# A change to a kernel

A Trainium2 kernel in Tile for eight cores. Each change is traced through the code before it is run; then its result is given, and at the end why.

## The inputs

From the reference program:

~~~python
D_MODEL = 2048
BATCH = 1
SEQ = 256
DEPTH = 1
EPS = 1e-6
N_BRANCH = 3
BRANCH_WIDTH = D_MODEL // 4
SGU_GROUPS = 8
SGU_GROUP_DIM = BRANCH_WIDTH // SGU_GROUPS
SGU_CHUNK = 128
MOBA_HEADS = 8
MOBA_HEAD_DIM = BRANCH_WIDTH // MOBA_HEADS
MOBA_BLOCK = 256
MOBA_TOPK = 3
MOBA_QBLOCK = 64
POOL_WINDOWS = (2, 4, 8, 16)
POOL_GROUPS = 4
POOL_GROUP_DIM = BRANCH_WIDTH // POOL_GROUPS
IN_SPLIT_POINTS = tuple(BRANCH_WIDTH * i for i in range(1, 7))
IN_WIDTH = 6 * BRANCH_WIDTH + N_BRANCH * D_MODEL
D_FF = 11 * D_MODEL // 4
CONV_WIDTH = 3
N_MOD = 6
kernel_name = "hybrid_sgu_moba_pool_block"
_first_inputs = setup_float32
_narrow_inputs = setup_float32
~~~

The reference program's inputs, by name, type and shape, before any split over the cores:

~~~text
x: bfloat16 [1, 256, 2048]
c: bfloat16 [1, 2048]
g_pre_mix: bfloat16 [1, 2048]
g_post_mix: bfloat16 [1, 2048]
g_pre_ffn: bfloat16 [1, 2048]
g_post_ffn: bfloat16 [1, 2048]
w_ada: bfloat16 [1, 2048, 12288]
b_ada: bfloat16 [1, 12288]
w_in: bfloat16 [1, 2048, 9216]
b_in: bfloat16 [1, 9216]
sgu_norm_g: bfloat16 [1, 512]
sgu_w: bfloat16 [1, 8, 128, 128]
sgu_b: bfloat16 [1, 8, 128]
pool_w: bfloat16 [1, 4, 128, 128]
pool_scale: bfloat16 [1, 512]
w_sgu_out: bfloat16 [1, 512, 2048]
w_moba_out: bfloat16 [1, 512, 2048]
w_pool_out: bfloat16 [1, 512, 2048]
w_out: bfloat16 [1, 2048, 2048]
w_up: bfloat16 [1, 2048, 11264]
w_conv: bfloat16 [1, 3, 11264]
b_conv: bfloat16 [1, 11264]
w_down: bfloat16 [1, 5632, 2048]
~~~

## The kernel

This version passes the check below.

~~~python
import ml_dtypes
import numpy as np
import concourse.bass as bass
from concourse import mybir
F32 = mybir.dt.float32
BF = mybir.dt.bfloat16
ACT = mybir.ActivationFunctionType
ALU = mybir.AluOpType
AX = mybir.AxisListType
EPS = 1e-6
ALL = ("core_a", "core_b", "hbm")
GROUPS = [list(range(8))]
def input_shard_spec():
    return {
        "w_sgu_out": (None, None, ALL),
        "w_moba_out": (None, None, ALL),
        "w_pool_out": (None, None, ALL),
        "w_out": (None, ALL, None),
        "w_down": (None, ALL, None),
        "sgu_w": (None, ALL, None, None),
        "sgu_b": (None, ALL, None),
        "sgu_norm_g": (None, ALL),
    }
def _const_tables():
    i = np.arange(128)
    ident = np.eye(128, dtype=np.float32)
    keep = (i[:, None] <= i[None, :]).astype(np.float32)
    k = np.arange(256)
    rel = k[None, :] - (128 + i[:, None])
    dist = np.where(rel <= 0, rel, -1e30).astype(np.float32)
    core = np.zeros((8, 128, 385), np.float32)
    for c in range(8):
        w = (2, 4, 8, 16)[c // 2]
        a = np.zeros((256, 256), np.float32)
        for tt in range(256):
            lo = max(tt + 1 - w, 0)
            a[lo : tt + 1, tt] = 1.0 / min(tt + 1, w)
        a -= np.eye(256, dtype=np.float32)
        core[c, :, 0:128] = a[0:128, 0:128]
        core[c, :, 128:256] = a[0:128, 128:256]
        core[c, :, 256:384] = a[128:256, 128:256]
        core[c, :, 384] = 2.0 ** -(c + 1)
    bf = ml_dtypes.bfloat16
    return ident.astype(bf), np.concatenate([keep, dist], axis=1).astype(bf), core.reshape(1024, 385).astype(bf)
def kernel(tc, ins, outs):
    nc = tc.nc
    V, S, G, T = nc.vector, nc.scalar, nc.gpsimd, nc.tensor
    ident_np, mask_np, core_np = _const_tables()
    ident_t = nc.inline_tensor(ident_np, name="own_ident_tbl")
    mask_t = nc.inline_tensor(mask_np, name="own_mask_tbl")
    core_t = nc.inline_tensor(core_np, name="own_core_tbl")
    x = ins["x"][0]
    w_ada, w_in, w_up, w_down = ins["w_ada"][0], ins["w_in"][0], ins["w_up"][0], ins["w_down"][0]
    b_in, b_ada = ins["b_in"][0], ins["b_ada"][0]
    with (
        tc.sbuf_pool(name="sb", bufs=1) as sb,
        tc.sbuf_pool(name="wk", bufs=2) as wk,
        tc.sbuf_pool(name="wr", bufs=6) as wr,
        tc.sbuf_pool(name="wf", bufs=6) as wf,
        tc.sbuf_pool(name="wc", bufs=6) as wc,
        tc.psum_pool(name="ps", bufs=8) as pp,
    ):
        def bank(shape, dt=F32, name="bank"):
            return pp.tile(shape, dt, name=name, tag="bank")
        chain = []
        def load(out, in_, window=1150000):
            d = nc.sync.dma_start(out=out, in_=in_)
            size = 2 * int(np.prod(out.shape))
            i, total = len(chain), size
            while i and total + chain[i - 1][1] <= window:
                i -= 1
                total += chain[i][1]
            if i:
                tc.add_manual_dep(
                    d.ins, chain[i - 1][0].ins.name,
                    mybir.DependencyInfo(mybir.DependencyClass.Sync, mybir.DependencyReason.DATA),
                    reason="few loads in flight",
                )
            chain.append((d, size))
            return d
        bigA = sb.tile([128, 4096], BF, name="bigA")
        bigB = sb.tile([128, 4096], BF, name="bigB")
        xg = bigA[:].rearrange("p (r f) -> p r f", r=8)
        rs = [bigA[:, 2048 * h : 2048 * h + 2048].rearrange("p (r f) -> p r f", r=8) for h in range(2)]
        y_r = [
            [bigB[:, 512 * (4 * h + b) : 512 * (4 * h + b) + 512].rearrange("p (i f) -> p i f", i=4) for b in range(3)]
            for h in range(2)
        ]
        h2g = [bigB[:, 2048 * h : 2048 * h + 2048].rearrange("p (r f) -> p r f", r=8) for h in range(2)]
        og = h2g
        modg1 = sb.tile([128, 8, 4], F32, name="modg1")
        modg2a = sb.tile([128, 8, 2], F32, name="modg2a")
        modg2b = sb.tile([128, 8, 4], F32, name="modg2b")
        modg3 = sb.tile([128, 8, 2], F32, name="modg3")
        st_r = [sb.tile([128, 8, 6], F32, name=f"st_r{h}") for h in range(2)]
        pr_r = [sb.tile([128, 8, 64], BF, name=f"pr_r{h}") for h in range(2)]
        outs_sh = [bigA, bigB, modg1, modg2a, modg2b, modg3, *st_r, *pr_r]
        wa1 = [wr.tile([128, 8, 256], BF, name=f"wa1_{i}", tag="ring") for i in range(4)]
        wb = [sb.tile([128, 8, 384], BF, name=f"wb{i}", tag=f"wb{i}") for i in range(2)]
        wgt = [[sb.tile([128, 8, 256], BF, name=f"wgt{b}{kk}", tag=f"big{2 * b + kk}") for kk in range(2)] for b in range(3)]
        wbr = [sb.tile([128, 4, 256], BF, name=f"wbr{b}") for b in range(2)]
        wpo = sb.tile([128, 4, 256], BF, name="wpo")
        wou = sb.tile([128, 2, 2048], BF, name="wou", tag="wou")
        hT = sb.tile([128, 16, 256], BF, name="hT", tag="hT")
        xo = sb.tile([128, 512], BF, name="xo")
        xres = [sb.tile([128, 256], BF, name=f"xres{h}") for h in range(2)]
        idt = sb.tile([128, 128], BF, name="idt")
        msk = sb.tile([128, 384], BF, name="msk")
        cort = sb.tile([128, 385], BF, name="cort")
        rows1 = sb.tile([128, 128], BF, name="rows1")
        rows2 = sb.tile([8, 704], BF, name="rows2")
        rows3 = sb.tile([9, 256], BF, name="rows3")
        sgw = sb.tile([128, 128], BF, name="sgw")
        plw = sb.tile([128, 4, 128], BF, name="plw")
        brow = sb.tile([1, 384], BF, name="brow")
        gbc = sb.tile([128, 64], BF, name="gbc")
        gp8 = sb.tile([8, 2, 256], BF, name="gp8")
        ident = idt[:]
        keep = msk[:, 0:128]
        dist = msk[:, 128:384]
        with tc.collective(replica_groups=GROUPS, shared_outs=[t[:] for t in outs_sh], sems=24) as cc, tc.manual_schedule():
            sem_i = [0]
            def send(pieces, dst, **pat):
                sem = cc.sems[sem_i[0]]
                sem_i[0] += 1
                total = 0
                for o, i in pieces:
                    total += cc.remote_dma_broadcast_einops(o, i, remote_sem=sem, **pat)
                cc.wait_inc(sem, total, acquire=[dst])
            def rows_of(ap):
                return ap.rearrange("(r p) -> r p", p=128)
            V.memset(rows1[:], 0.0)
            mhalf = sb.tile([128, 1], F32, name="mhalf")
            V.memset(mhalf[:], -0.5)
            ones = sb.tile([1, 128], BF, name="ones")
            V.memset(ones[:], 1.0)
            S.dma_start(out=rows1[0:16, :], in_=rows_of(ins["c"][0]))
            S.dma_start(out=rows1[16:32, :], in_=rows_of(ins["g_pre_mix"][0]))
            S.dma_start(out=rows1[32:36, :], in_=rows_of(ins["pool_scale"][0]))
            S.dma_start(out=rows1[36:37, :], in_=ins["sgu_b"][0])
            S.dma_start(out=rows1[40:56, :], in_=rows_of(ins["g_pre_ffn"][0]))
            nc.sync.dma_start(out=idt[:], in_=ident_t[:, :])
            load(wpo[:], ins["w_pool_out"][0].rearrange("(g p) n -> p g n", p=128))
            for b, nm in enumerate(("w_sgu_out", "w_moba_out")):
                load(wbr[b][:], ins[nm][0].rearrange("(p i) n -> p i n", i=4))
            pid_sp = nc.sync.partition_id()
            nc.sync.dma_start(
                out=xo[:], in_=x[bass.ds(pid_sp * 32, 32), :].rearrange("t (q f) -> (t q) f", q=4)
            )
            def load_k(t, w, kk, col, n):
                for j in range(2):
                    r0 = 1024 * kk + 512 * j
                    load(
                        t[:, 4 * j : 4 * j + 4, :],
                        w[r0 : r0 + 512, bass.ds(pid_sp * n + col, n)].rearrange("(k p) n -> p k n", p=128),
                    )
            for kk in range(2):
                for m in range(2):
                    load_k(wa1[2 * kk + m], w_ada, kk, 2048 * m, 256)
            for kk in range(2):
                load_k(wb[kk], w_in, kk, 0, 384)
            for b in range(3):
                for kk in range(2):
                    load_k(wgt[b][kk], w_in, kk, 3072 + 2048 * b, 256)
            for n in range(2):
                for k in range(2):
                    load(
                        wou[:, k, 1024 * n : 1024 * n + 1024],
                        ins["w_out"][0, 128 * k : 128 * k + 128, 1024 * n : 1024 * n + 1024],
                    )
            wa2 = []
            for m in (2, 4, 3):
                for kk in range(2):
                    t = wr.tile([128, 8, 256], BF, name=f"wa2_{m}{kk}", tag="ring")
                    load_k(t, w_ada, kk, 2048 * m, 256)
                    wa2.append(t)
            def load_ffn():
                tags = {"A2": "wb0", "B2": "wb1", "A3": "hT", "B3": "wou"}
                for i in range(4):
                    for half, nm in ((0, "A"), (1, "B")):
                        key = f"{nm}{i}"
                        wu[key] = sb.tile([128, 4, 768 - 64 * half], BF, name="wu" + key, tag=tags.get(key, "wu" + key))
                    for j in range(2):
                        for half, nm in ((0, "A"), (1, "B")):
                            r0 = 512 * i + 256 * j
                            load(
                                wu[f"{nm}{i}"][:, 2 * j : 2 * j + 2, 0:704],
                                w_up[r0 : r0 + 256, bass.ds(pid_sp * 704 + 5632 * half, 704)].rearrange(
                                    "(k p) n -> p k n", p=128
                                ),
                            )
                for i in range(6):
                    wd.append(sb.tile([128, 2048], BF, name=f"wd{i}", tag=f"big{i}"))
                load(wd[5][64:128, :], w_down[640:704, :])
                for i in range(5):
                    for n in range(2):
                        s = slice(1024 * n, 1024 * n + 1024)
                        load(wd[i][:, s], w_down[128 * i : 128 * i + 128, s])
                for kk in range(2):
                    t = wr.tile([128, 8, 256], BF, name=f"wa3_{kk}", tag="ring")
                    load_k(t, w_ada, kk, 2048 * 5, 256)
                    wa3.append(t)
            wu, wd, wa3 = {}, [], []
            pid_g = nc.gpsimd.partition_id()
            G.dma_start(out=rows3[0:6, :], in_=b_ada.rearrange("(m n) -> m n", m=6)[:, bass.ds(pid_g * 256, 256)])
            G.dma_start(
                out=rows3[6:9, :], in_=b_in[3072:9216].rearrange("(m n) -> m n", m=3)[:, bass.ds(pid_g * 256, 256)]
            )
            pid_v = nc.vector.partition_id()
            grp = sb.tile([128, 48], F32, name="grp")
            V.tensor_reduce(grp[:, 0:16], ident.rearrange("p (t q) -> p t q", q=8), AX.X, ALU.add)
            V.tensor_reduce(grp[:, 16:48], ident.rearrange("p (t q) -> p t q", q=4), AX.X, ALU.add)
            blk = sb.tile([128, 16, 8], F32, name="blk")
            blk4 = sb.tile([128, 32, 4], F32, name="blk4")
            V.tensor_scalar(
                blk4[:], grp[:, 16:48].rearrange("p (t o) -> p t o", o=1).broadcast_to([128, 32, 4]), 1.0 / 2048.0, None, ALU.mult
            )
            V.tensor_scalar(
                blk[:], grp[:, 0:16].rearrange("p (t o) -> p t o", o=1).broadcast_to([128, 16, 8]), 1.0 / 2048.0, None, ALU.mult
            )
            perm = sb.tile([128, 128], BF, name="perm")
            V.tensor_copy(perm[:].rearrange("p (t q) -> p t q", q=8), ident.rearrange("p (q t) -> p t q", q=8))
            sel = sb.tile([8, 16, 8], BF, name="sel")
            V.tensor_copy(sel[:], idt[0:8, 0:8].rearrange("p (o q) -> p o q", o=1).broadcast_to([8, 16, 8]))
            def rstd_of(var_ap, name):
                ve = wk.tile([128, 1], F32, name="ve", tag="ve_" + name)
                V.tensor_scalar(ve[:], var_ap, EPS, None, ALU.add)
                r = wk.tile([128, 1], F32, name=name, tag=name)
                G.tensor_tensor(r[:], ve[:], mhalf[:], ALU.pow)
                return r
            def token_rstd(src, name, block, width):
                junk = wk.tile([128, width], BF, name="jk", tag="jk")
                s = wk.tile([128, 1], F32, name="s", tag="s_" + name)
                S.activation(junk[:], src, ACT.Square, accum_out=s[:])
                pm = bank([128, 1])
                T.matmul(pm[:], block, s[:], start=True, stop=True)
                return rstd_of(pm[:], name)
            r = token_rstd(xo[:], "rx", blk4[:].rearrange("p t q -> p (t q)"), 512)
            xn = sb.tile([128, 512], BF, name="xn")
            V.tensor_scalar(xn[:], xo[:], r[:, 0:1], None, ALU.mult)
            px = bank([128, 4, 128], BF)
            for i in range(4):
                T.transpose(px[:, i, :], xn[:, 128 * i : 128 * i + 128], ident)
            xs = sb.tile([128, 512], BF, name="xs")
            V.tensor_copy(
                xs[:].rearrange("p (q i t) -> p q i t", q=4, i=4), px[:].rearrange("p i (t q) -> p q i t", q=4)
            )
            send([(xg, xs[:])], xg, repeat="R p f -> S p R f")
            tp = bank([128, 128], BF)
            T.transpose(tp[:], rows1[:], ident)
            vec = sb.tile([128, 56], F32, name="vec")
            V.tensor_copy(vec[:], tp[:, 0:56])
            gpre, psc, sgb, gpre2 = vec[:, 16:32], vec[:, 32:36], vec[:, 36:37], vec[:, 40:56]
            th = sb.tile([128, 16], F32, name="th")
            S.activation(th[:], vec[:, 0:16], ACT.Tanh, scale=0.5)
            cnd = sb.tile([128, 16], F32, name="cnd")
            V.scalar_tensor_tensor(cnd[:], th[:], 1.0, vec[:, 0:16], ALU.add, ALU.mult)
            cond = sb.tile([128, 16], BF, name="cond")
            V.tensor_scalar(cond[:], cnd[:], 0.5, None, ALU.mult)
            t3 = bank([128, 2, 10], BF)
            for e in range(2):
                T.transpose(t3[:, e, 0:9], rows3[:, 128 * e : 128 * e + 128], idt[0:9, 0:9])
            vec3 = sb.tile([128, 9, 2], F32, name="vec3")
            V.tensor_copy(vec3[:].rearrange("p m e -> p e m"), t3[:, :, 0:9])
            bgh = sb.tile([128, 6], F32, name="bgh")
            V.tensor_scalar(bgh[:], vec3[:, 6:9, :].rearrange("p m e -> p (m e)"), 0.5, None, ALU.mult)
            pb = [sb.tile([128, 22, 64], BF, name=f"pb{h}") for h in range(2)]
            G.dma_start(out=brow[:], in_=b_in[bass.ds(pid_g * 384, 384)].rearrange("(o n) -> o n", o=1))
            G.dma_start(out=cort[:], in_=core_t[bass.ds(pid_g * 128, 128), :])
            G.dma_start(out=gbc[:], in_=ins["sgu_norm_g"][0].rearrange("(o n) -> o n", o=1).broadcast_to([128, 64]))
            for h in range(2):
                G.memset(pb[h][:], 0.0)
            def gemv(parts, dst):
                pm = bank([128, 2 * len(parts)])
                last = (1, len(parts) - 1, 1, 7)
                for kk in range(2):
                    for i, (tiles, m) in enumerate(parts):
                        for e in range(2):
                            for k in range(8):
                                T.matmul(
                                    pm[:, 2 * i + e : 2 * i + e + 1],
                                    tiles[kk][:, k, 128 * e : 128 * e + 128],
                                    cond[:, 8 * kk + k : 8 * kk + k + 1],
                                    start=(kk, i, e, k) == (0, 0, 0, 0),
                                    stop=(kk, i, e, k) == last,
                                )
                for i, (tiles, m) in enumerate(parts):
                    V.tensor_tensor(dst[:, 2 * i : 2 * i + 2], pm[:, 2 * i : 2 * i + 2], vec3[:, m, :], ALU.add)
            ml1 = sb.tile([128, 4], F32, name="ml1")
            gemv([((wa1[0], wa1[2]), 0), ((wa1[1], wa1[3]), 1)], ml1)
            send([(modg1[:], ml1[:])], modg1[:], repeat="R p f -> S p R f")
            for n in range(3):
                G.dma_start(
                    out=(msk, sgw, plw)[n][:],
                    in_=(mask_t[:, :], ins["sgu_w"][0, 0], ins["pool_w"][0].rearrange("g (p r) d -> (g p) r d", r=4))[n],
                )
            for n in range(2):
                G.dma_start(out=gp8[:, n, :], in_=ins[("g_post_mix", "g_post_ffn")[n]][0].rearrange("(q f) -> q f", q=8))
            for h in range(2):
                G.dma_start(
                    out=xres[h][:], in_=x[bass.ds(pid_g * 16 + 128 * h, 16), :].rearrange("t (q f) -> (t q) f", q=8)
                )
            G.dma_start(
                out=rows2[0:6, :],
                in_=ins["w_conv"][0].rearrange("v (a n) -> (v a) n", a=2)[:, bass.ds(pid_g * 704, 704)],
            )
            G.dma_start(
                out=rows2[6:8, :], in_=ins["b_conv"][0].rearrange("(a n) -> a n", a=2)[:, bass.ds(pid_g * 704, 704)]
            )
            warm = bank([128, 256])
            for n in range(40):
                T.matmul(warm[:], ident, xs[:, 0:256], start=True, stop=True)
            a1 = sb.tile([128, 8, 2], F32, name="a1")
            V.scalar_tensor_tensor(
                a1[:], modg1[:, :, 2:4], 1.0, gpre.rearrange("p (r e) -> p r e", e=2), ALU.add, ALU.mult
            )
            for j in range(16):
                o = hT[:, j, :].rearrange("p (r t) -> p r t", r=8)
                i = xg[:, :, 32 * j : 32 * j + 32]
                sc, sh = a1[:, j // 2, j % 2 : j % 2 + 1], modg1[:, j // 2, j % 2 : j % 2 + 1]
                if j % 3 == 1:
                    S.activation(o, i, ACT.Identity, bias=sh, scale=sc)
                else:
                    V.tensor_scalar(o, i, sc, sh, ALU.mult, ALU.add)
            sec = [sb.tile([128, 6, 64], BF, name=f"sec{h}") for h in range(2)]
            qT = sb.tile([64, 256], BF, name="qT")
            kT = sb.tile([64, 256], BF, name="kT")
            gu_g = [sb.tile([128, 64], F32, name=f"gug{h}") for h in range(2)]
            gu_b = [sb.tile([128, 64], F32, name=f"gub{h}") for h in range(2)]
            gvv = [sb.tile([128, 2, 64], F32, name=f"gvv{h}") for h in range(2)]
            rot = (pid_v * 6) % 8
            def project(h):
                tok = slice(128 * h, 128 * h + 128)
                pt = bank([128, 384])
                for k in range(16):
                    T.matmul(pt[:], hT[:, k, tok], wb[k // 8][:, k % 8, :], start=k == 0, stop=False)
                T.matmul(pt[:], ones[:], brow[:], start=False, stop=True)
                p6 = pt[:].rearrange("p (s n) -> p s n", n=64)
                V.tensor_copy(pb[h][:, bass.ds(rot + 8, 6), :], p6)
                V.tensor_copy(pb[h][:, bass.ds(rot, 6), :], p6)
                send(
                    [(pr_r[h][:], pb[h][:, 8:16, :].rearrange("p s f -> p (s f)"))], pr_r[h][:],
                    rearrange="R p (S f) -> S p R f",
                )
            def sections(h):
                for s in (1, 0, 2, 3, 5, 4):
                    V.tensor_copy(sec[h][:, s, :], pr_r[h][:, bass.ds((pid_v + 8 * s) // 6, 1), :].rearrange("p o f -> p (o f)"))
                    if s == 1:
                        S.activation(gvv[h][:, 1, :], sec[h][:, 1, :], ACT.Gelu_apprx_tanh)
                    if s == 0:
                        S.activation(gvv[h][:, 0, :], sec[h][:, 0, :], ACT.Gelu_apprx_tanh)
            def sgu_stats(h):
                st = sb.tile([128, 6], F32, name=f"st{h}")
                V.bn_stats(st[:], gvv[h][:, 1, :])
                send([(st_r[h][:], st[:])], st_r[h][:], repeat="R p f -> S p R f")
            def sgu_gates(h):
                V.tensor_tensor(gu_g[h][:], gvv[h][:, 0, :], gbc[:], ALU.mult)
                V.tensor_scalar(gu_b[h][:], gvv[h][:, 0, :], sgb, None, ALU.mult)
            def share_y(h, b, src):
                send([(y_r[h][b], src)], y_r[h][b], repeat="R (p i) f -> S (R p) i f", sizes={"i": 4, "p": 16})
            def qk(h):
                tok = slice(128 * h, 128 * h + 128)
                pq = bank([128, 128], BF)
                T.transpose(pq[:], sec[h][:, 2:4, :].rearrange("p s n -> p (s n)"), ident)
                V.tensor_scalar(qT[:, tok], pq[0:64, :], 0.125, None, ALU.mult)
                V.tensor_copy(kT[:, tok], pq[64:128, :])
            def pool_branch(h):
                po = bank([64, 128])
                if h == 0:
                    T.matmul(po[:], sec[0][:, 5, :], cort[:, 0:128], start=True, stop=True)
                else:
                    T.matmul(po[:], sec[0][:, 5, :], cort[:, 128:256], start=True, stop=False)
                    T.matmul(po[:], sec[1][:, 5, :], cort[:, 256:384], start=False, stop=True)
                yp = sb.tile([64, 128], BF, name=f"yp{h}")
                V.tensor_copy(yp[:], po[:])
                share_y(h, 2, yp[:])
            def moba_scores(h):
                n = 128 * (h + 1)
                sc = bank([128, 256])
                T.matmul(sc[:, 0:n], qT[:, 128 * h : 128 * h + 128], kT[:, 0:n], start=True, stop=True)
                lg = wf.tile([128, 256], F32, name="lg", tag="f1k")
                V.scalar_tensor_tensor(lg[:, 0:n], dist[:, 256 - n : 256], slope[:, 0:1], sc[:, 0:n], ALU.mult, ALU.add)
                mx = wk.tile([128, 1], F32, name="mx", tag="mx")
                V.tensor_reduce(mx[:], lg[:, 0:n], AX.X, ALU.max, negate=True)
                ex = wf.tile([128, 256], F32, name="ex", tag="f1k")
                sm = wk.tile([128, 1], F32, name="sm", tag="sm")
                S.activation(ex[:, 0:n], lg[:, 0:n], ACT.Exp, bias=mx[:, 0:1], accum_out=sm[:])
                return ex, sm
            def moba_probs(h, ex, sm):
                n = 128 * (h + 1)
                ri = wk.tile([128, 1], F32, name="ri", tag="ri")
                V.reciprocal(ri[:], sm[:])
                pr = wk.tile([128, 256], BF, name="pr", tag="pr")
                V.tensor_scalar(pr[:, 0:n], ex[:, 0:n], ri[:, 0:1], None, ALU.mult)
                ptp = bank([128, 2, 128], BF)
                for a in range(h + 1):
                    T.transpose(ptp[:, a, :], pr[:, 128 * a : 128 * a + 128], ident)
                pT = wk.tile([128, 2, 128], BF, name="pT", tag="pT")
                V.tensor_copy(pT[:, 0 : h + 1, :], ptp[:, 0 : h + 1, :])
                return pT
            def moba_values(h, pT):
                ov = bank([64, 128])
                for a in range(h + 1):
                    T.matmul(ov[:], sec[a][:, 4, :], pT[:, a, :], start=a == 0, stop=a == h)
                ym = sb.tile([64, 128], BF, name=f"ym{h}")
                V.tensor_copy(ym[:], ov[:])
                share_y(h, 1, ym[:])
            def sgu_norm(h):
                mv = wk.tile([128, 2], F32, name="mv", tag="mv")
                V.bn_aggr(mv[:], st_r[h][:].rearrange("p r f -> p (r f)"))
                r = rstd_of(mv[:, 1:2], "rv")
                vn = wk.tile([128, 64], BF, name="vn", tag="vn")
                V.tensor_scalar(vn[:], gvv[h][:, 1, :], mv[:, 0:1], r[:, 0:1], ALU.subtract, ALU.mult)
                return vn
            def sgu_mix(h, vn):
                mx = bank([128, 64])
                T.matmul(mx[:], sgT[:], vn[:], start=True, stop=True)
                y1 = wk.tile([128, 64], F32, name="y1", tag="y1")
                V.tensor_tensor(y1[:], mx[:], gu_g[h][:], ALU.mult)
                y2 = wk.tile([128, 64], BF, name="y2", tag="y2")
                V.tensor_tensor(y2[:], y1[:], gu_b[h][:], ALU.add)
                return y2
            def sgu_send(h, y2):
                yt = bank([64, 128], BF)
                T.transpose(yt[:], y2[:], ident)
                ys = sb.tile([64, 128], BF, name=f"ys{h}")
                V.tensor_copy(ys[:], yt[:])
                share_y(h, 0, ys[:])
            gt = [sb.tile([128, 2, 256], BF, name=f"gt{b}") for b in range(3)]
            def gate(b, c, h0=0, nh=2):
                tok = slice(128 * h0, 128 * (h0 + nh))
                pg = bank([128, 128 * nh])
                for k in range(16):
                    T.matmul(
                        pg[:], wgt[b][k // 8][:, k % 8, 128 * c : 128 * c + 128], hT[:, k, tok], start=k == 0, stop=k == 15
                    )
                S.activation(gt[b][:, c, tok], pg[:], ACT.Tanh, bias=bgh[:, 2 * b + c : 2 * b + c + 1], scale=0.5)
            plT = sb.tile([128, 4, 128], BF, name="plT")
            wpp = sb.tile([128, 4, 256], BF, name="wpp")
            sgT = sb.tile([128, 128], BF, name="sgT")
            slope = sb.tile([128, 1], F32, name="slope")
            def sgu_weights():
                tq = bank([128, 128], BF)
                T.transpose(tq[:], sgw[:], ident)
                V.tensor_tensor(sgT[:], tq[:], keep, ALU.mult)
            def pool_transposes():
                tl = bank([128, 4, 128], BF)
                for i in range(4):
                    T.transpose(tl[:, i, :], plw[:, i, :], ident)
                V.tensor_copy(plT[:], tl[:])
                for g in range(4):
                    G.tensor_scalar(wpo[:, g, :], wpo[:, g, :], psc[:, g : g + 1], None, ALU.mult)
            def pool_weights():
                for i2 in range(2):
                    pw = bank([128, 2, 256])
                    for i in range(2):
                        for g in range(4):
                            T.matmul(
                                pw[32 * g : 32 * g + 32, i, :],
                                plT[:, 2 * i2 + i, 32 * g : 32 * g + 32],
                                wpo[:, g, :],
                                start=True,
                                stop=True,
                                tile_position=(0, 32 * g),
                            )
                    S.copy(wpp[:, 2 * i2 : 2 * i2 + 2, :], pw[:])
            def merge(h):
                tok = slice(128 * h, 128 * h + 128)
                parts = []
                for b, w in enumerate((wbr[0], wbr[1], wpp)):
                    pb_ = bank([128, 2, 128])
                    for c in range(2):
                        for i in range(4):
                            T.matmul(
                                pb_[:, c, :], w[:, i, 128 * c : 128 * c + 128], y_r[h][b][:, i, :], start=i == 0, stop=i == 3
                            )
                    t = wf.tile([128, 2, 128], F32, name=f"mg{b}", tag="f1k")
                    V.scalar_tensor_tensor(t[:], gt[b][:, :, tok], 1.0, pb_[:], ALU.add, ALU.mult)
                    parts.append(t)
                V.tensor_tensor(parts[0][:], parts[0][:], parts[1][:], ALU.add)
                mg = wk.tile([128, 2, 128], BF, name="mg", tag="mg")
                V.tensor_tensor(mg[:], parts[0][:], parts[2][:], ALU.add)
                return mg
            def partial_out(h, lhs, rhs, nk, scale, between=()):
                sbp = wk.tile([128, 2048], BF, name="sbp", tag="sbp")
                sem = cc.sems[sem_i[0]]
                sem_i[0] += 1
                total = 0
                for n in range(4):
                    po = bank([128, 512])
                    for k in range(nk):
                        T.matmul(po[:], lhs(k), rhs(k, n), start=k == 0, stop=k == nk - 1)
                    o = sbp[:, 512 * n : 512 * n + 512]
                    if n % 2:
                        V.tensor_scalar(o, po[:], scale, None, ALU.mult)
                    else:
                        S.activation(o, po[:], ACT.Copy, scale=scale)
                    total += cc.remote_dma_broadcast_einops(
                        rs[h][32 * n : 32 * n + 32], o, remote_sem=sem,
                        rearrange="R (S t) (q f) -> S (q t) R f", sizes={"t": 16, "q": 2},
                    )
                    if n < len(between):
                        between[n]()
                cc.wait_inc(sem, total, acquire=[rs[h]])
            def w_out_half(h, mg):
                partial_out(h, lambda k: mg[:, k, :], lambda k, n: wou[:, k, 512 * n : 512 * n + 512], 2, 0.5)
            def spread(src, name):
                mb = wk.tile([128, 2, 16, 8], BF, name="mb", tag="mb")
                pb_ = bank([128, 2, 128])
                for e in range(2):
                    V.tensor_copy(mb[:, e], src[:, :, e].rearrange("p (o r) -> p o r", o=1).broadcast_to([128, 16, 8]))
                    T.matmul(pb_[:, e, :], mb[:, e].rearrange("p t r -> p (t r)"), ident, start=True, stop=True)
                return pb_[:].rearrange("p e d -> p (e d)")
            gpb = [sb.tile([128, 256], F32, name=f"gpb{i}") for i in range(2)]
            gg1, gg2 = gpb
            ml2a = sb.tile([128, 2], F32, name="ml2a")
            ml2b = sb.tile([128, 4], F32, name="ml2b")
            ml3 = sb.tile([128, 2], F32, name="ml3")
            cw = sb.tile([128, 44], F32, name="cw")
            def small_tables():
                for i in range(2):
                    pb_ = bank([128, 256])
                    T.matmul(pb_[:], sel[:].rearrange("p t q -> p (t q)"), gp8[:, i, :], start=True, stop=True)
                    S.copy(gpb[i][:], pb_[:])
                tw = bank([128, 6, 8], BF)
                for i in range(5):
                    T.transpose(tw[:, i, :], rows2[:, 128 * i : 128 * i + 128], idt[0:8, 0:8])
                T.transpose(tw[0:64, 5, :], rows2[:, 640:704], idt[0:8, 0:8])
                cw3 = cw[:].rearrange("p (v i) -> p v i", i=11)
                for a in range(2):
                    V.tensor_copy(cw3[:, :, 6 * a : 6 * a + 5], tw[:, 0:5, a::2].rearrange("p i v -> p v i"))
                    V.tensor_copy(cw3[64 * a : 64 * a + 64, :, 5], tw[0:64, 5, a::2])
            def reduced(r):
                py = bank([128, 256])
                for k in range(8):
                    T.matmul(py[:], perm[:], r[:, k, :], start=k == 0, stop=k == 7)
                return py
            blk_ = blk[:].rearrange("p t q -> p (t q)")
            x2 = [sb.tile([128, 256], F32, name=f"x2_{h}") for h in range(2)]
            def square_sum(src, name):
                junk = wk.tile([128, 256], BF, name="jk", tag="jk")
                s = wk.tile([128, 1], F32, name="s", tag="s_" + name)
                S.activation(junk[:], src, ACT.Square, accum_out=s[:])
                return s
            def token_mean(s, name):
                pm = bank([128, 1])
                T.matmul(pm[:], blk_, s[:], start=True, stop=True)
                return rstd_of(pm[:], name)
            def middle(h):
                py = reduced(rs[h])
                s = square_sum(py[:], "r1")
                yield
                r = token_mean(s, "r1")
                t = wf.tile([128, 256], F32, name="t1", tag="f1k")
                V.scalar_tensor_tensor(t[:], py[:], r[:, 0:1], gg1[:], ALU.mult, ALU.mult)
                V.tensor_tensor(x2[h][:], t[:], xres[h][:], ALU.add)
                s = square_sum(x2[h][:], "r2")
                yield
                r = token_mean(s, "r2")
                hb = wk.tile([128, 256], BF, name="hb", tag="hb")
                V.tensor_scalar(hb[:], x2[h][:], r[:, 0:1], None, ALU.mult)
                yield
                pt = bank([128, 2, 128], BF)
                for e in range(2):
                    T.transpose(pt[:, e, :], hb[:, 128 * e : 128 * e + 128], ident)
                hs = sb.tile([128, 256], BF, name=f"hs{h}")
                V.tensor_copy(
                    hs[:].rearrange("p (e q t) -> p e q t", e=2, q=8), pt[:].rearrange("p e (t q) -> p e q t", q=8)
                )
                send([(h2g[h], hs[:])], h2g[h], repeat="R p f -> S p R f")
                yield
            a2 = sb.tile([128, 8, 2], F32, name="a2")
            h2T = sb.tile([128, 16, 256], BF, name="h2T")
            def modulate(h):
                for k in range(16):
                    q, e = k // 2, k % 2
                    o = h2T[:, k, 128 * h : 128 * h + 128].rearrange("p (r t) -> p r t", r=8)
                    i = h2g[h][:, :, 128 * e + 16 * q : 128 * e + 16 * q + 16]
                    sc, sh = a2[:, q, e : e + 1], modg2b[:, q, 2 + e : 3 + e]
                    if k % 3 == 1:
                        S.activation(o, i, ACT.Identity, bias=sh, scale=sc)
                    else:
                        V.tensor_scalar(o, i, sc, sh, ALU.mult, ALU.add)
            actT = sb.tile([128, 6, 256], BF, name="actT")
            zs = [sb.tile([128, 258], BF, name=f"zs{i}") for i in range(11)]
            for i in range(11):
                G.memset(zs[i][:, 0:2], 0.0)
            pz = []
            order = (5, 0, 6, 1, 7, 2, 8, 3, 9, 4, 10)
            slot = {t: i for i, t in enumerate(order)}
            def tails(i):
                for j in range(2):
                    G.tensor_copy(wu[f"A{i}"][:, 2 * j : 2 * j + 2, 704:768], wu[f"B{i}"][:, 2 * j : 2 * j + 2, 640:704])
            def up(h, i, tiles=order, js=(0, 1)):
                wl, wr_ = wu[f"A{i}"], wu[f"B{i}"]
                tok = slice(128 * h, 128 * h + 128)
                for t in tiles:
                    s = slot[t]
                    o = pz[h][s // 4][:, s % 4, :]
                    for kk in [2 * j + d for j in js for d in range(2)]:
                        k = 4 * i + kk
                        w = wl[:, kk, 128 * t : 128 * t + 128] if t < 6 else wr_[:, kk, 128 * t - 768 : 128 * t - 640]
                        T.matmul(
                            o, w, h2T[:, k, tok], start=k == 0 and s % 4 == 0, stop=k == 15 and s in (3, 7, 10)
                        )
            def conv(h, i):
                c0 = 128 * h
                p = pz[h][slot[i] // 4][:, slot[i] % 4, :]
                S.copy(zs[i][:, 2 + c0 : 130 + c0], p)
                acc = wc.tile([128, 128], F32, name="acc", tag="acc")
                S.activation(acc[:], p, ACT.Identity, bias=cw[:, 33 + i : 34 + i], scale=cw[:, 22 + i : 23 + i])
                V.scalar_tensor_tensor(
                    acc[:], zs[i][:, 1 + c0 : 129 + c0], cw[:, 11 + i : 12 + i], acc[:], ALU.mult, ALU.add
                )
                V.scalar_tensor_tensor(acc[:], zs[i][:, c0 : 128 + c0], cw[:, i : i + 1], acc[:], ALU.mult, ALU.add)
                return acc
            def glu(h, i, ga, va):
                tok = slice(128 * h, 128 * h + 128)
                gl = wk.tile([128, 128], F32, name="gl", tag="gl")
                if i == 5:
                    S.activation(gl[64:128, :], ga[0:64, :], ACT.Gelu_apprx_tanh)
                    G.tensor_tensor(actT[64:128, 5, tok], gl[64:128, :], ga[64:128, :], ALU.mult)
                else:
                    S.activation(gl[:], ga[:], ACT.Gelu_apprx_tanh)
                    G.tensor_tensor(actT[:, i, tok], gl[:], va[:], ALU.mult)
            def finish_up(h, chunks):
                acc, ready = {}, []
                for t in order:
                    for c in chunks:
                        up(h, c, (t,))
                    if slot[t] in (3, 7, 10):
                        for u in order[slot[t] // 4 * 4 : slot[t] + 1]:
                            acc[u] = conv(h, u)
                            while ready:
                                glu(h, *ready.pop())
                            if u == 5:
                                ready.append((5, acc[5], None))
                            elif u > 5:
                                ready.append((u - 6, acc[u - 6], acc[u]))
                while ready:
                    glu(h, *ready.pop())
            load_ffn()
            project(0)
            V.tensor_copy(slope[:], cort[:, 384:385])
            project(1)
            gate(0, 0, 0, 1)
            sections(0)
            sgu_stats(0)
            gate(0, 1, 0, 1)
            qk(0)
            pool_branch(0)
            sections(1)
            sgu_stats(1)
            sgu_gates(0)
            sgu_gates(1)
            gate(1, 0, 0, 1)
            ex0 = moba_scores(0)
            qk(1)
            pool_branch(1)
            sgu_weights()
            gate(1, 1, 0, 1)
            ex1 = moba_scores(1)
            vn0 = sgu_norm(0)
            pT0 = moba_probs(0, *ex0)
            gate(2, 0, 0, 1)
            y20 = sgu_mix(0, vn0)
            vn1 = sgu_norm(1)
            moba_values(0, pT0)
            pool_transposes()
            gate(2, 1, 0, 1)
            sgu_send(0, y20)
            pT1 = moba_probs(1, *ex1)
            y21 = sgu_mix(1, vn1)
            pool_weights()
            moba_values(1, pT1)
            sgu_send(1, y21)
            gate(0, 0, 1, 1)
            mg0 = merge(0)
            gate(0, 1, 1, 1)
            gate(1, 0, 1, 1)
            w_out_half(0, mg0)
            small_tables()
            gate(1, 1, 1, 1)
            gemv([((wa2[0], wa2[1]), 2)], ml2a)
            send([(modg2a[:], ml2a[:])], modg2a[:], repeat="R p f -> S p R f")
            gate(2, 0, 1, 1)
            mid0 = middle(0)
            next(mid0)
            gate(2, 1, 1, 1)
            V.tensor_tensor(gg1[:], spread(modg2a, "g1"), gg1[:], ALU.mult)
            next(mid0)
            mg1 = merge(1)
            next(mid0)
            w_out_half(1, mg1)
            next(mid0)
            gemv([((wa2[2], wa2[3]), 4), ((wa2[4], wa2[5]), 3)], ml2b)
            send([(modg2b[:], ml2b[:])], modg2b[:], repeat="R p f -> S p R f")
            V.scalar_tensor_tensor(
                a2[:], modg2b[:, :, 0:2], 1.0, gpre2.rearrange("p (r e) -> p r e", e=2), ALU.add, ALU.mult
            )
            modulate(0)
            tails(0)
            pz.append([bank([128, 4, 128]) for _ in range(3)])
            up(0, 0, js=(0,))
            mid1 = middle(1)
            next(mid1)
            up(0, 0, js=(1,))
            next(mid1)
            tails(1)
            up(0, 1, js=(0,))
            next(mid1)
            up(0, 1, js=(1,))
            next(mid1)
            modulate(1)
            tails(2)
            tails(3)
            up(0, 2)
            pz.append([bank([128, 4, 128]) for _ in range(3)])
            up(1, 0)
            finish_up(0, (3,))
            up(1, 1)
            finish_up(1, (2, 3))
            def down(h, between=()):
                tok = slice(128 * h, 128 * h + 128)
                def lhs(k):
                    return actT[64:128, 5, tok] if k == 0 else actT[:, k - 1, tok]
                def rhs(k, n):
                    s = slice(512 * n, 512 * n + 512)
                    return wd[5][64:128, s] if k == 0 else wd[k - 1][:, s]
                partial_out(h, lhs, rhs, 6, 1.0, between)
            def finish(h):
                py = reduced(rs[h])
                s = square_sum(py[:], "r3")
                yield
                r = token_mean(s, "r3")
                t = wf.tile([128, 256], F32, name="t3", tag="f1k")
                V.scalar_tensor_tensor(t[:], py[:], r[:, 0:1], gg2[:], ALU.mult, ALU.mult)
                ob = wk.tile([128, 256], BF, name="ob", tag="ob")
                V.tensor_tensor(ob[:], t[:], x2[h][:], ALU.add)
                send([(og[h], ob[:])], og[h], repeat="R p f -> S p R f")
                nc.sync.dma_start(
                    out=outs[0][0, 128 * h : 128 * h + 128, :].rearrange("(r t) (q f) -> (t q) r f", t=16, q=8), in_=og[h]
                )
                yield
            def mod3():
                gemv([((wa3[0], wa3[1]), 5)], ml3)
                send([(modg3[:], ml3[:])], modg3[:], repeat="R p f -> S p R f")
            down(0, (lambda: None, mod3))
            V.tensor_tensor(gg2[:], spread(modg3, "g2"), gg2[:], ALU.mult)
            fin0, fin1 = finish(0), finish(1)
            down(1, (lambda: None, lambda: next(fin0), lambda: next(fin0)))
            next(fin1)
            next(fin1)
~~~

## The check

Each version is built for the chip and then run in the instruction-level simulator with its race detector on. The run must end, and the outputs must be finite and agree with the reference within bounds. A version can fail by a data race, a semaphore race, a deadlock, NaN or inf, wrong values, a read of memory that it has not written, or a refusal by the build. The simulator fills memory that was never written with NaN and refuses most reads of bytes that still belong to an earlier tile. Tile gives a tile its slot at its first write; tiles of one tag take their slots in the order in which the code first writes them, while other ready work may be reordered; a deadlock over slots is found when the kernel is built.

## Change 1, to the kernel above

~~~diff
--- before.py
+++ after.py
@@ -134,16 +134,14 @@
             V.memset(mhalf[:], -0.5)
             ones = sb.tile([1, 128], BF, name="ones")
             V.memset(ones[:], 1.0)
+            pid_sp = nc.sync.partition_id()
+            S.dma_start(out=idt[:], in_=ident_t[:, :])
             S.dma_start(out=rows1[0:16, :], in_=rows_of(ins["c"][0]))
+            S.dma_start(out=wpo[:], in_=ins["w_pool_out"][0].rearrange("(g p) n -> p g n", p=128))
             S.dma_start(out=rows1[16:32, :], in_=rows_of(ins["g_pre_mix"][0]))
-            S.dma_start(out=rows1[32:36, :], in_=rows_of(ins["pool_scale"][0]))
-            S.dma_start(out=rows1[36:37, :], in_=ins["sgu_b"][0])
-            S.dma_start(out=rows1[40:56, :], in_=rows_of(ins["g_pre_ffn"][0]))
-            nc.sync.dma_start(out=idt[:], in_=ident_t[:, :])
-            load(wpo[:], ins["w_pool_out"][0].rearrange("(g p) n -> p g n", p=128))
-            for b, nm in enumerate(("w_sgu_out", "w_moba_out")):
-                load(wbr[b][:], ins[nm][0].rearrange("(p i) n -> p i n", i=4))
-            pid_sp = nc.sync.partition_id()
+            S.dma_start(out=wbr[0][:], in_=ins["w_sgu_out"][0].rearrange("(p i) n -> p i n", i=4))
+            G.dma_start(out=rows1[32:36, :], in_=rows_of(ins["pool_scale"][0]))
+            G.dma_start(out=rows1[36:37, :], in_=ins["sgu_b"][0])
             nc.sync.dma_start(
                 out=xo[:], in_=x[bass.ds(pid_sp * 32, 32), :].rearrange("t (q f) -> (t q) f", q=4)
             )
@@ -162,6 +160,7 @@
             for b in range(3):
                 for kk in range(2):
                     load_k(wgt[b][kk], w_in, kk, 3072 + 2048 * b, 256)
+            load(wbr[1][:], ins["w_moba_out"][0].rearrange("(p i) n -> p i n", i=4))
             for n in range(2):
                 for k in range(2):
                     load(
@@ -191,6 +190,7 @@
                             )
                 for i in range(6):
                     wd.append(sb.tile([128, 2048], BF, name=f"wd{i}", tag=f"big{i}"))
+                V.memset(wd[5][0:64, :].bitcast(F32), 0.0)
                 load(wd[5][64:128, :], w_down[640:704, :])
                 for i in range(5):
                     for n in range(2):
@@ -206,6 +206,7 @@
             G.dma_start(
                 out=rows3[6:9, :], in_=b_in[3072:9216].rearrange("(m n) -> m n", m=3)[:, bass.ds(pid_g * 256, 256)]
             )
+            G.dma_start(out=rows1[40:56, :], in_=rows_of(ins["g_pre_ffn"][0]))
             pid_v = nc.vector.partition_id()
             grp = sb.tile([128, 48], F32, name="grp")
             V.tensor_reduce(grp[:, 0:16], ident.rearrange("p (t q) -> p t q", q=8), AX.X, ALU.add)
@@ -264,12 +265,19 @@
             V.tensor_copy(vec3[:].rearrange("p m e -> p e m"), t3[:, :, 0:9])
             bgh = sb.tile([128, 6], F32, name="bgh")
             V.tensor_scalar(bgh[:], vec3[:, 6:9, :].rearrange("p m e -> p (m e)"), 0.5, None, ALU.mult)
+            for g in range(4):
+                S.activation(wpo[:, g, :], wpo[:, g, :], ACT.Copy, scale=psc[:, g : g + 1])
             pb = [sb.tile([128, 22, 64], BF, name=f"pb{h}") for h in range(2)]
             G.dma_start(out=brow[:], in_=b_in[bass.ds(pid_g * 384, 384)].rearrange("(o n) -> o n", o=1))
             G.dma_start(out=cort[:], in_=core_t[bass.ds(pid_g * 128, 128), :])
             G.dma_start(out=gbc[:], in_=ins["sgu_norm_g"][0].rearrange("(o n) -> o n", o=1).broadcast_to([128, 64]))
             for h in range(2):
                 G.memset(pb[h][:], 0.0)
+            def warm_up(n):
+                warm = bank([128, 256])
+                for _ in range(n):
+                    T.matmul(warm[:], ident, xs[:, 0:256], start=True, stop=True)
+            warm_up(10)
             def gemv(parts, dst):
                 pm = bank([128, 2 * len(parts)])
                 last = (1, len(parts) - 1, 1, 7)
@@ -307,9 +315,7 @@
             G.dma_start(
                 out=rows2[6:8, :], in_=ins["b_conv"][0].rearrange("(a n) -> a n", a=2)[:, bass.ds(pid_g * 704, 704)]
             )
-            warm = bank([128, 256])
-            for n in range(40):
-                T.matmul(warm[:], ident, xs[:, 0:256], start=True, stop=True)
+            warm_up(22)
             a1 = sb.tile([128, 8, 2], F32, name="a1")
             V.scalar_tensor_tensor(
                 a1[:], modg1[:, :, 2:4], 1.0, gpre.rearrange("p (r e) -> p r e", e=2), ALU.add, ALU.mult
@@ -448,8 +454,6 @@
                 for i in range(4):
                     T.transpose(tl[:, i, :], plw[:, i, :], ident)
                 V.tensor_copy(plT[:], tl[:])
-                for g in range(4):
-                    G.tensor_scalar(wpo[:, g, :], wpo[:, g, :], psc[:, g : g + 1], None, ALU.mult)
             def pool_weights():
                 for i2 in range(2):
                     pw = bank([128, 2, 256])
@@ -502,8 +506,8 @@
                     if n < len(between):
                         between[n]()
                 cc.wait_inc(sem, total, acquire=[rs[h]])
-            def w_out_half(h, mg):
-                partial_out(h, lambda k: mg[:, k, :], lambda k, n: wou[:, k, 512 * n : 512 * n + 512], 2, 0.5)
+            def w_out_half(h, mg, between=()):
+                partial_out(h, lambda k: mg[:, k, :], lambda k, n: wou[:, k, 512 * n : 512 * n + 512], 2, 0.5, between)
             def spread(src, name):
                 mb = wk.tile([128, 2, 16, 8], BF, name="mb", tag="mb")
                 pb_ = bank([128, 2, 128])
@@ -582,6 +586,7 @@
                     else:
                         V.tensor_scalar(o, i, sc, sh, ALU.mult, ALU.add)
             actT = sb.tile([128, 6, 256], BF, name="actT")
+            G.memset(actT[0:64, 5, :], 0.0)
             zs = [sb.tile([128, 258], BF, name=f"zs{i}") for i in range(11)]
             for i in range(11):
                 G.memset(zs[i][:, 0:2], 0.0)
@@ -676,25 +681,24 @@
             sgu_send(1, y21)
             gate(0, 0, 1, 1)
             mg0 = merge(0)
-            gate(0, 1, 1, 1)
-            gate(1, 0, 1, 1)
-            w_out_half(0, mg0)
-            small_tables()
-            gate(1, 1, 1, 1)
             gemv([((wa2[0], wa2[1]), 2)], ml2a)
             send([(modg2a[:], ml2a[:])], modg2a[:], repeat="R p f -> S p R f")
+            gate(0, 1, 1, 1)
+            w_out_half(0, mg0)
+            gemv([((wa2[2], wa2[3]), 4), ((wa2[4], wa2[5]), 3)], ml2b)
+            send([(modg2b[:], ml2b[:])], modg2b[:], repeat="R p f -> S p R f")
+            small_tables()
+            gate(1, 0, 1, 1)
+            V.tensor_tensor(gg1[:], spread(modg2a, "g1"), gg1[:], ALU.mult)
+            gate(1, 1, 1, 1)
+            mid0, mid1 = middle(0), middle(1)
+            next(mid0)
             gate(2, 0, 1, 1)
-            mid0 = middle(0)
             next(mid0)
             gate(2, 1, 1, 1)
-            V.tensor_tensor(gg1[:], spread(modg2a, "g1"), gg1[:], ALU.mult)
-            next(mid0)
             mg1 = merge(1)
             next(mid0)
-            w_out_half(1, mg1)
-            next(mid0)
-            gemv([((wa2[2], wa2[3]), 4), ((wa2[4], wa2[5]), 3)], ml2b)
-            send([(modg2b[:], ml2b[:])], modg2b[:], repeat="R p f -> S p R f")
+            w_out_half(1, mg1, (lambda: None, lambda: next(mid0)))
             V.scalar_tensor_tensor(
                 a2[:], modg2b[:, :, 0:2], 1.0, gpre2.rearrange("p (r e) -> p r e", e=2), ALU.add, ALU.mult
             )
@@ -702,7 +706,6 @@
             tails(0)
             pz.append([bank([128, 4, 128]) for _ in range(3)])
             up(0, 0, js=(0,))
-            mid1 = middle(1)
             next(mid1)
             up(0, 0, js=(1,))
             next(mid1)
@@ -723,10 +726,9 @@
             def down(h, between=()):
                 tok = slice(128 * h, 128 * h + 128)
                 def lhs(k):
-                    return actT[64:128, 5, tok] if k == 0 else actT[:, k - 1, tok]
+                    return actT[:, k, tok]
                 def rhs(k, n):
-                    s = slice(512 * n, 512 * n + 512)
-                    return wd[5][64:128, s] if k == 0 else wd[k - 1][:, s]
+                    return wd[k][:, 512 * n : 512 * n + 512]
                 partial_out(h, lhs, rhs, 6, 1.0, between)
             def finish(h):
                 py = reduced(rs[h])
@@ -737,6 +739,7 @@
                 V.scalar_tensor_tensor(t[:], py[:], r[:, 0:1], gg2[:], ALU.mult, ALU.mult)
                 ob = wk.tile([128, 256], BF, name="ob", tag="ob")
                 V.tensor_tensor(ob[:], t[:], x2[h][:], ALU.add)
+                yield
                 send([(og[h], ob[:])], og[h], repeat="R p f -> S p R f")
                 nc.sync.dma_start(
                     out=outs[0][0, 128 * h : 128 * h + 128, :].rearrange("(r t) (q f) -> (t q) r f", t=16, q=8), in_=og[h]
@@ -749,5 +752,7 @@
             V.tensor_tensor(gg2[:], spread(modg3, "g2"), gg2[:], ALU.mult)
             fin0, fin1 = finish(0), finish(1)
             down(1, (lambda: None, lambda: next(fin0), lambda: next(fin0)))
-            next(fin1)
-            next(fin1)
+            next(fin0)
+            warm_up(8)
+            for _ in range(3):
+                next(fin1)
~~~

### Trace

1. The hunks in the diff's order.
   - The `idt` load, the `wpo` load and `wbr[0]` move to the ACT queue. Three `rows1` slices move to the GpSimd queue. `pid_sp` is read earlier.
   - `wbr[1]` joins the `load` chain after `wgt`.
   - `V.memset(wd[5][0:64, :].bitcast(F32), 0.0)` is added in `load_ffn` (tag `big5`).
   - The `wpo` scaling moves from GpSimd to ScalarE and goes earlier.
   - `warm_up` uses tag `bank`, with 10, 22 and 8 matmuls.
   - `w_out_half` takes `between`.
   - `actT[0:64, 5, :]` is zeroed on GpSimd.
   - The two `wa2` gemvs, `small_tables`, the gates, `spread` and the `middle` steps are reordered.
   - `down` contracts 128 partitions for all six k.
   - `finish` has three yields.

2. Early loads. Are all `rows1` slices present before `T.transpose(tp[:], rows1[:], ident)`? Rows 0:16 and 16:32 come from ACT; 32:36, 36:37 and 40:56 come from GpSimd. All follow `V.memset(rows1[:], 0.0)` and precede the transpose in the code, so the tracked tile accesses order them. Rows 37:40 stay zero. `idt` is written before the first V reduction over `ident`. `wbr[0]` and `wbr[1]` are both written before `merge(0)`. `pid_sp` still precedes its first use in `bass.ds(pid_sp * 32, 32)`.

3. `wpo` scaling. `psc = vec[:, 32:36]` is written by `V.tensor_copy(vec[:], tp[:, 0:56])` before the new loop. Each `psc[:, g : g + 1]` is a [128,1] fp32 SBUF operand, and the Trainium skill's page "ScalarE: Activation LUTs" allows scale as a per-partition pointer. Input and output are the same bf16 slice, element for element. The old GpSimd loop is gone, so the scale is applied once. `pool_weights` reads `wpo` later. The values hold.

4. `down` arithmetic. Old k = 0 took 64 rows from `actT[64:128, 5]` and `wd[5][64:128]`. New k = 5 takes 128 rows. Rows 0:64 of `actT[:, 5]` are zeroed by GpSimd, and `glu` for i == 5 writes only 64:128. Rows 0:64 of `wd[5]` must be finite, and the new memset gives them zero. [64, 2048] bf16 seen as fp32 is [64, 1024], 4096 bytes per partition, which matches the slot of `wgt` (8·256·2 = 4096). Contents and size are right, which leaves when the memset can run.

5. When does `wd[5]` get its slot? Its tag is `big{i}` with i = 5. `wgt[b][kk]` has tag `big{2 * b + kk}`, so b = 2, kk = 1 is `big5`, in pool `sb` with bufs=1. `wgt[2][1]` is written by `load_k` earlier. Its readers are the `gate(2, ...)` matmuls for k = 8..15: `gate(2, 0, 0, 1)`, `gate(2, 1, 0, 1)`, `gate(2, 0, 1, 1)`, and last `gate(2, 1, 1, 1)`. The first write of `wd[5]` is now the V memset. Before, it was the SP load of rows 64:128. So a VectorE instruction now waits for the last of those matmuls.

6. Where does that memset stand on VectorE's queue? `load_ffn()` is called immediately before `project(0)`. The whole body runs under `tc.manual_schedule()`, and the hand interleaving with `next(mid0)` and lambdas fits queues that follow written order. On that reading the V order is: the `hT` modulation, the memset of `wd[5]`, then `project(0)`'s `V.tensor_copy(pb[h][:, bass.ds(rot + 8, 6), :], p6)`, the copies in `sections(0)`, `bn_stats`, and so on. The PSUM page says VectorE's queue is strict FIFO, so the later copies cannot pass a blocked memset.

7. Following TensorE. `project(0)` runs 16 matmuls plus the bias row into one bank, `project(1)` does the same, and `gate(0, 0, 0, 1)` and `gate(0, 1, 0, 1)` can run. Then comes `qk(0)`: `T.transpose(pq[:], sec[h][:, 2:4, :]...)`. It needs `sec[0]`, written by `V.tensor_copy(sec[h][:, s, :], pr_r[h]...)`. That needs `pr_r[0]`, which is sent from `pb[0]`, written by V after the memset. TensorE stops at this transpose, since its matmuls keep program order. `gate(2, 0, 0, 1)` stands behind it, and `gate(2, 1, 1, 1)` much further behind.

8. The cycle closes. The memset waits for the release of `wgt[2][1]`; the release waits for `gate(2, 1, 1, 1)`; that waits behind `qk(0)`; that waits for `sec[0]`; that waits for V copies behind the memset. Could another `big5` slot break it? bufs=1 gives none. Did the old code have this edge? The old first write was a DMA on SP, and nothing that SP issues after it (the `wd` loads, `wa3`, the output store) is needed before the gates finish. There the wait was harmless.

9. Does reordering of ready work rescue it? If the scheduler could hold the memset back and place later V work first, the cycle would vanish. The printed lines do not show the body of `manual_schedule`; its name and the hand ordering speak against it. This is the one uncertainty.

10. The reordered middle section. The `wa2` tiles are loaded on SP before `load_ffn`; the last four reuse `wa1` slots freed by the first gemv. `gg1` is filled by `small_tables` before the `spread` product. `mid0` takes four steps: three direct, and the fourth inside `w_out_half(1)`, which sends `h2g[0]` before `modulate(0)`. `mid1` still has four `next` calls. The bytes of `h2g[0]` overlap `y_r[0]`, but each core's send follows `rs[0]` from all cores, hence their `merge(0)` reads.

11. Semaphores and banks. Sends: xg 1, modg1 1, pr 2, st 2, y 6, partial_out 4, modg2a 1, modg2b 1, h2g 2, modg3 1, og 2, total 23 of 24. `pz` takes 3 then 6 of 8 banks, as before. The last `warm_up(8)` reads live `xs` and `idt`.

12. `finish`. `fin0` is advanced twice in `down(1)` and once after it, reaching its send; `fin1` is advanced three times. Both output stores are issued.

13. Weighing. The arithmetic, semaphore count and new operands hold. The one fault followed to its end is the slot wait of `wd[5]` on VectorE, which on in-order queues is met on every schedule, during the build and before any value is computed. The forecast is a deadlock over slot `big5`, with the remaining chance resting on a scheduler that delays the memset.

Verdict before the run: it deadlocks (chance of passing: 24 in 100).

### Result

The version deadlocked.

~~~text
concourse.bass_interp.DeadlockException: Deadlock detected!
Tile wd5_497 (needed by I-498, InstMemset from kernel.py::193) is waiting for a slot of tag 'big5' of pool 'sb' (bufs=1); all of that tag's slots are held by wgt21_133.
Tile wuA3_486 (needed by I-488, InstDMACopy from kernel.py::67) is waiting for a slot of tag 'hT' of pool 'sb' (bufs=1); all of that tag's slots are held by hT_138.
If the tiles on a line above must be live at the same time, raise bufs= for their tag or give some of them another tag.
Core 0, ins I-489, InstDMACopy from kernel.py::67 deadlocked waiting for instruction I-488, InstDMACopy from kernel.py::67 to start in instruction I-489
Core 0, ins I-490, InstDMACopy from kernel.py::67 deadlocked waiting for instruction I-489, InstDMACopy from kernel.py::67 to start in instruction I-490
Core 0, ins I-501, InstDMACopy from kernel.py::67 deadlocked waiting for instruction I-500, InstDMACopy from kernels/tile_own_22a016c2
~~~

## Trying a fix

Steps 5 to 8 found it: I-498 is the `wd[5]` memset needing `big5`, held by `wgt21_133`. The `hT` line concerns `wuA3_486` and I-488; I-489, I-490 and I-501 queue behind loads. The message is cut. The first write must return to the SP load, with zeros supplied after the gates.

~~~diff
--- before.py
+++ after.py
@@ -191,5 +191,4 @@
                 for i in range(6):
                     wd.append(sb.tile([128, 2048], BF, name=f"wd{i}", tag=f"big{i}"))
-                V.memset(wd[5][0:64, :].bitcast(F32), 0.0)
                 load(wd[5][64:128, :], w_down[640:704, :])
                 for i in range(5):
@@ -723,4 +722,5 @@
             finish_up(0, (3,))
             up(1, 1)
+            V.memset(wd[5][0:64, :].bitcast(F32), 0.0)
             finish_up(1, (2, 3))
             def down(h, between=()):
~~~

The SP load becomes the first write of `wd[5]`. VectorE reaches the memset after the convolutions of `finish_up(0, (3,))`, whose matmuls follow every gate and `w_out_half(1)`, so neither `big5` nor the loads ahead depend on it. Zeros still precede `down(0)`. No semaphore or space is added. Should Tile make the memset wait for the load, that load needs nothing later. The rest is the reordered middle and the 128-row contraction; their counts hold. Chance of passing: 85 in 100.

The patched version passed the check.

The run confirms that the ring over `big5` is gone and that the 128-row `down` and the reordered middle pass the simulator; the patched version was not run on a chip. The patch cures the fault and keeps every part of the change, giving up only the early zeroing. "The first write must return to the SP load" is too strong: a memset after the gates could come first, with the load after it. Directly before `down(0, ...)` would also do.

## Why change 1 failed

A first write waits for its slot, and in a fixed queue order it holds everything behind it. The slot rule comes from the check's text, the written order from the printed code, and the strict FIFO of VectorE from the Trainium skill's page "PSUM — Partial Sum Buffer". Before the change the first write of `wd[5]` was a load on SP, and a waiting SP queue held up nothing that the gates needed.

On a chip. The build stops while the instructions are being ordered, so no program exists and nothing reaches a chip.

The trace in hindsight. The forecast was right, with the real cause. Steps 5 to 8 decided it, and they hold. The send count recounts to 23 of 24, and the `big5` slot to 8·256·2 = 4096 bytes per partition.

Step 9 left open the unprinted body of `manual_schedule`; the deadlock shows that the memset was not moved behind the later VectorE work. The patched version shows that the zeroing for `down` and the reordered middle section pass the check. The chance of 24 was cautious for a ring already followed to its close.

To carry over. When an instruction becomes the first write of a tile while every slot of its tag is still held, find the last use of the tile whose slot it needs. In a hand-ordered kernel, check whether that use depends, even through other engines, on anything queued behind the new first write on its engine.
